# A change to a kernel

A Trainium2 kernel in raw Bass. Each change is traced through the code before it is run; then its result is given, and at the end why.

## The inputs

From the reference program:

~~~python
D_MODEL = 1024
BATCH = 1
SEQ = 256
DEPTH = 1
HEAD_DIM = D_MODEL // 8
DN_HEADS = 4
DN_DK = HEAD_DIM
DN_DV = HEAD_DIM
DN_CONV = 4
DN_CHUNK = 64
FOX_HEADS = 4
FOX_HD = HEAD_DIM
FOX_BLOCK = 128
MOE_EXPERTS = 32
MOE_TOPK = 4
MOE_FF = D_MODEL
MOE_BLOCK = 128
SWIGLU_LIMIT = 7.0
SWIGLU_ALPHA = 1.702
N_MOD = 6
RMS_EPS = 1e-6
L2_EPS = 1e-6
DN_QKV = DN_HEADS * (2 * DN_DK + DN_DV)
DN_W = DN_HEADS * DN_DV
FOX_W = FOX_HEADS * FOX_HD
IN_SIZES = (DN_QKV, DN_W, DN_HEADS, DN_HEADS, 3 * FOX_W, FOX_HEADS, D_MODEL, D_MODEL)
N_IN = sum(IN_SIZES)
kernel_name = "hybrid_deltanet_fox_moe_adaln"
_drawn_inputs = setup_inputs
def setup_inputs(seed: int = 0) -> dict:
    key = jax.random.key(seed)
    ks = jax.random.split(key, 24)
    f32 = jnp.float32
    nrm = jax.random.normal
    x = nrm(ks[0], (BATCH, SEQ, D_MODEL), f32)
    c = nrm(ks[1], (BATCH, D_MODEL), f32)
    w_ada = nrm(ks[2], (DEPTH, D_MODEL, N_MOD * D_MODEL), f32) * (0.5 * D_MODEL ** -0.5)
    b_ada = 0.02 * nrm(ks[3], (DEPTH, N_MOD * D_MODEL), f32)
    g_norm1 = 1.0 + 0.02 * nrm(ks[4], (DEPTH, D_MODEL), f32)
    w_in = nrm(ks[5], (DEPTH, D_MODEL, N_IN), f32) * D_MODEL ** -0.5
    conv_w = nrm(ks[6], (DEPTH, DN_CONV, DN_QKV), f32) * DN_CONV ** -0.5
    a_log = jnp.log(jax.random.uniform(ks[7], (DEPTH, DN_HEADS), f32, 1.0, 16.0))
    dt = jnp.exp(jax.random.uniform(ks[8], (DEPTH, DN_HEADS), f32, math.log(1e-3), math.log(1e-1)))
    dt_bias = jnp.log(jnp.expm1(dt))
    g_onorm = 1.0 + 0.02 * nrm(ks[9], (DEPTH, DN_DV), f32)
    b_fgate = jax.random.uniform(ks[10], (DEPTH, FOX_HEADS), f32, 1.0, 4.0)
    w_o_delta = nrm(ks[11], (DEPTH, DN_W, D_MODEL), f32) * DN_W ** -0.5
    w_o_fox = nrm(ks[12], (DEPTH, FOX_W, D_MODEL), f32) * FOX_W ** -0.5
    w_out = nrm(ks[13], (DEPTH, D_MODEL, D_MODEL), f32) * D_MODEL ** -0.5
    g_norm2 = 1.0 + 0.02 * nrm(ks[14], (DEPTH, D_MODEL), f32)
    w_router = nrm(ks[15], (DEPTH, D_MODEL, MOE_EXPERTS), f32) * D_MODEL ** -0.5
    b_router = 0.01 * nrm(ks[16], (DEPTH, MOE_EXPERTS), f32)
    w_gate_up = nrm(ks[17], (DEPTH, MOE_EXPERTS, D_MODEL, 2 * MOE_FF), f32) * D_MODEL ** -0.5
    b_gate_up = 0.01 * nrm(ks[18], (DEPTH, MOE_EXPERTS, 2 * MOE_FF), f32)
    w_down = nrm(ks[19], (DEPTH, MOE_EXPERTS, MOE_FF, D_MODEL), f32) * MOE_FF ** -0.5
    b_down = 0.01 * nrm(ks[20], (DEPTH, MOE_EXPERTS, D_MODEL), f32)
    g_final = 1.0 + 0.02 * nrm(ks[21], (D_MODEL,), f32)
    return {"x": x, "c": c, "w_ada": w_ada, "b_ada": b_ada, "g_norm1": g_norm1, "w_in": w_in,
            "conv_w": conv_w, "a_log": a_log, "dt_bias": dt_bias, "g_onorm": g_onorm, "b_fgate": b_fgate,
            "w_o_delta": w_o_delta, "w_o_fox": w_o_fox, "w_out": w_out, "g_norm2": g_norm2,
            "w_router": w_router, "b_router": b_router, "w_gate_up": w_gate_up, "b_gate_up": b_gate_up,
            "w_down": w_down, "b_down": b_down, "g_final": g_final}
def setup_inputs(seed=0):
    import zlib
    import numpy as np
    out = dict(_drawn_inputs(seed))
    spreads = {}
    factors = {'g_norm1': 2.874,
     'g_onorm': 4.882,
     'b_gate_up': 55.644,
     'b_down': 64.0,
     'g_final': 7.412,
     'g_norm2': 6.842,
     'b_router': 7.585}
    for name, (base, spread) in spreads.items():
        noise = np.random.default_rng([zlib.crc32(name.encode()), seed]).standard_normal(out[name].shape)
        drawn = base * np.exp(spread * noise) if base else spread * noise
        out[name] = __import__('jax').numpy.asarray(drawn.astype(out[name].dtype))
    for name, factor in factors.items():
        out[name] = (out[name] * factor).astype(out[name].dtype)
    return out
~~~

## The kernel

This version passes the check below. Parts that the changes do not touch are left out, as marked.

~~~python
from contextlib import ExitStack
import concourse.bass as bass
from concourse import mybir
F32 = mybir.dt.float32
U32 = mybir.dt.uint32
F32R = mybir.dt.float32r
ALU = mybir.AluOpType
ACT = mybir.ActivationFunctionType
AX = mybir.AxisListType
P = 128
BIG = 1e30
def mask_columns():
# ... lines 13 to 25 left out
def layer_kernel(nc, x, c, w_ada, b_ada, g_norm1, w_in, conv_w, a_log, dt_bias, g_onorm, b_fgate,
                 w_o_delta, w_o_fox, w_out, g_norm2, w_router, b_router, w_gate_up, b_gate_up,
                 w_down, b_down, g_final, kept_masks, early_masks, out):
    T, D = x.shape[1], x.shape[2]
    KD = D // P
    TT = T // P
    HD = g_onorm.shape[1]
    H = a_log.shape[1]
    CH = 64
# ... lines 35 to 44 left out
    UNIT = 2048
# ... lines 46 to 55 left out
    with ExitStack() as ctx:
# ... lines 57 to 65 left out
        ps = ctx.enter_context(nc.psum_tensor("ps", [P, 8, 512], F32))
# ... lines 67 to 69 left out
        def S(name):
            if name not in sems:
                sems[name] = ctx.enter_context(nc.semaphore(name))
            return sems[name]
        flat = ring[:, :, :].rearrange("p u n -> p (u n)")
        def arena(at, n):
            return flat[:, NSTREAM * UNIT + at:NSTREAM * UNIT + at + n]
        def keep(at, n):
            return kept[:, at:at + n]
        def arena_r(name, at, n):
            return rounded(name, ring_at + 4 * (NSTREAM * UNIT + at), n)
# ... lines 81 to 113 left out
        x1sq = keep(3072, 1024).rearrange("p (t n) -> p t n", t=TT)
        run_rows = keep(o + 2793, 512)
        mod_rows = keep(8704, 512)
        small_t = keep(9216, 256)
        fox_e0 = keep(0, 512).rearrange("p (h n) -> p h n", h=H)
        fox_e1 = keep(512, 1024).rearrange("p (h n) -> p h n", h=H)
        fox_p0 = keep(1536, 512).rearrange("p (h n) -> p h n", h=H)
        fox_p1 = arena(10240, 1024).rearrange("p (h n) -> p h n", h=H)
        fox_pt0 = keep(0, 1024).rearrange("p (h n) -> p h n", h=H)
        fox_pt1 = keep(1024, 512).rearrange("p (h n) -> p h n", h=H)
        gates = arena(0, 4096).rearrange("p (m n) -> p m n", n=T)
        zT = arena(4096, 1024).rearrange("p (m n) -> p m n", n=T)
        qkv = arena(8192, 3072).rearrange("p (m n) -> p m n", n=T)
        qn, kn, vT = qkv[:, 0:4, :], qkv[:, 4:8, :], qkv[:, 8:12, :]
# ... lines 128 to 134 stand in the diff
        attn_t = arena(21504, 1024).rearrange("p (t h n) -> p t h n", t=TT, h=H)
        tmp = arena(22528, 2048)
        Lm = arena(5120, 1024).rearrange("p (t h n) -> p t h n", t=TT, h=H)
        Mm = arena(6144, 1024).rearrange("p (t h n) -> p t h n", t=TT, h=H)
        Rm = arena(7168, 1024).rearrange("p (t h n) -> p t h n", t=TT, h=H)
        Xm = arena(16384, 1024).rearrange("p (t h n) -> p t h n", t=TT, h=H)
        Um = arena(17408, 1024).rearrange("p (t h n) -> p t h n", t=TT, h=H)
        dec_l = arena(22528, 1024).rearrange("p (t h n) -> p t h n", t=TT, h=H)
        dec_a = arena(23552, 1024).rearrange("p (t h n) -> p t h n", t=TT, h=H)
        u_sb = dec_l
        w_t = dec_a
        state = Lm[:, 0]
        vnew = Mm
        o_sb = Rm
        exg = keep(o + 1257, 1024).rearrange("p (h n) -> p h n", h=H)
        oaT_hi_r = arena_r("oaT_hi", 9216, 1024).rearrange("p (h n) -> p h n", h=H)
        oaT_lo_r = arena_r("oaT_lo", 8192, 1024).rearrange("p (h n) -> p h n", h=H)
        obT_hi_r = arena_r("obT_hi", 10240, 1024).rearrange("p (h n) -> p h n", h=H)
        obT_lo_r = arena_r("obT_lo", 11264, 1024).rearrange("p (h n) -> p h n", h=H)
        def km(name):
            a, w = KEPT[name]
            return masks_kept[:, a:a + w]
        def em(name, w=None):
            a, w0 = EARLY[name]
            return masks_early[:, a:a + (w or w0)]
        ident = km("ident")
# ... lines 161 to 168 left out
        y8, ab8, e8, u8, l8, g8 = [sm(16).rearrange("p (t h) -> p t h", t=TT) for _ in range(6)]
        ea = sm(4)
        cums = sm(48).rearrange("p (a t h) -> p a t h", a=3, t=TT)
        bx = sm(8).rearrange("p (t h) -> p t h", t=TT)
        kdf = sm(8).rearrange("p (t h) -> p t h", t=TT)
        eg = sm(16).rearrange("p (h n) -> p h n", h=H)
# ... lines 175 to 183 left out
        lg, part, chosen = [sm(64).rearrange("p (t e) -> p t e", t=TT) for _ in range(3)]
# ... lines 185 to 192 left out
        wsmall = arena(21412, KD * 12).rearrange("p (k c) -> p k c", k=KD)
        wsmall_lo_r = arena_r("wsmall_lo", 21520 + KD * 12, KD * 12).rearrange("p (k c) -> p k c", k=KD)
        wsmall_hi_r = arena_r("wsmall_hi", 21520, KD * 12).rearrange("p (k c) -> p k c", k=KD)
        rstd = gt2_row[:, 0:256]
        BCVEC = {"c": 0, "b_ada": KD, "g1": 7 * KD, "g2": 8 * KD, "conv": 9 * KD, "go": 9 * KD + 48}
        vrows = tmp[:, 0:P]
# ... lines 199 to 212 left out
        def bank(b, a=0, n=512):
            return ps[:, b, a:a + n]
# ... lines 215 to 222 left out
        def ada_part(part, ks=range(KD)):
# ... lines 224 to 279 left out
        def _(sp):
            def stream(n):
# ... lines 282 to 290 left out
                dst = unit_sb(n)
                if view:
                    dst = dst.rearrange(view[0], **view[1])
                sp.dma_start(dst, src).then_inc(S(f"slot_in{n % NSTREAM}"), 16)
# ... lines 295 to 302 left out
            for dst, src in ((alog_b, a_log[0]), (dt_b, dt_bias[0]), (fg_b, b_fgate[0]), (brout, b_router[0])):
                sp.dma_start(dst, src.partition_broadcast(P)).then_inc(S("narrow_in"), 16)
# ... lines 305 to 384 left out
            def last_by_need(I, i):
# ... lines 386 to 393 left out
                for half, sem in enumerate((S("dn_last_in0"), S("dn_last_in1"))):
                    at = 4 * UNIT + half * UNIT
                    sp.dma_start(flat[:, at:at + UNIT].rearrange("p (k n) -> p k n", k=2),
                                 rows[:, 2 * half:2 * half + 2, :]).then_inc(sem, 16)
# ... lines 398 to 419 left out
            for t, d, step in ((0, 0, 3), (0, 1, 5), (1, 1, 6)):
                cols = slice(512 * d, 512 * d + 512)
                sp.wait_ge(S("norm_steps"), step)
                sp.dma_start(out[0, t * P:(t + 1) * P, cols], x2[:, t, cols]).then_inc(S("out_done"), 16)
        @block.tensor
        def _(pe):
            def mm(dst, lhsT, rhs, start, stop):
                return pe.matmul(dst, lhsT, rhs, start=start, stop=stop, skip_group_check=True)
            pe.wait_ge(S("small_in"), 112)
            pe.transpose(bank(7, 0, 121), vrows[0:121, :], ident[0:121, 0:121]).then_inc(S("vecs_t"), 1)
# ... lines 430 to 442 left out
            def mod_transposes(part, b):
                pe.wait_ge(S("mod_rows_sb"), part + 1)
# ... lines 445 to 457 left out
            def ada_over_rows(part, b):
                pe.wait_ge(S("ada_added"), sums_before(part, KD))
# ... lines 460 to 485 left out
            def chunk_pairs(banks, a, b):
                for t in range(TT):
                    for h in range(H):
                        for r in range(2):
                            rows = slice(r * CH, r * CH + CH)
                            toks = slice(t * P + r * CH, t * P + r * CH + CH)
                            last = mm(ps[rows, banks[t], h * P + r * CH:h * P + r * CH + CH], a[:, h, toks],
# ... lines 493 to 495 left out
            def three_passes(dst, stat, mov, k):
                for i, (a, b) in enumerate(((0, 0), (0, 1), (1, 0))):
                    last = mm(dst, stat[a], mov[b], k == 0 and i == 0, k == KD - 1 and i == 2)
# ... lines 499 to 504 left out
            def project_split(name, u, ms):
# ... lines 506 to 514 left out
                for m in ms:
                    cols = slice(m * P, (m + 1) * P)
                    pe.wait_ge(S("split_lo"), 2 * ns + (2 if name == "fv" else m + 1))
                    for k in range(KD):
                        if name == "fv":
                            last = three_passes(bank(b, m * T, T), (hT_hi_r[:, k, cols], hT_lo_r[:, k, cols]),
                                                (hi[:, k, :], lo[:, k, :]), k)
                        else:
                            last = three_passes(bank(b, m * T, T), (hi[:, k, cols], lo[:, k, cols]),
# ... lines 524 to 527 left out
            def project(name, u, ms=(0, 1)):
                n = nproj[0]
                b = n % 2
                if (name, u) in SPLIT:
                    last = project_split(name, u, ms)
                    if ms[-1] == 1:
                        last.then_inc(S("unit_used"), 1)
                        nproj[0] += 1
                    return
                w = unit_arrived(pe, name, u).rearrange("p (k n) -> p k n", k=KD)
                if ms[0] == 0 and n >= 2:
                    bank_free(n)
                for m in ms:
                    for k in range(KD):
                        if n == 0 and m == 0 and k % 4 == 0:
                            pe.wait_ge(S("hT_low" if k == 0 else "hT_high"), 1)
                        lhsT, rhs = w[:, k, m * P:(m + 1) * P], hT_first[:, k, :]
                        last = mm(bank(b, m * T, T), lhsT, rhs, k == 0, k == KD - 1)
                if ms[-1] == 1:
                    last.then_inc(S("unit_used"), 1)
                    nproj[0] += 1
            for u in range(6):
                project("dn", u)
            pe.wait_ge(S("hT_split"), 2)
            for k in range(KD):
                last = three_passes(ps[0:12, 2, 0:T], (wsmall_hi_r[:, k, :], wsmall_lo_r[:, k, :]),
                                    (hT_hi_r[:, k, :], hT_lo_r[:, k, :]), k)
            last.then_inc(S("small_ps"), 1)
            project("fqk", 0)
            pe.wait_ge(S("small_t_ready"), 1)
            for t in range(TT):
                last = pe.transpose(bank(2, 256 + 12 * t, 12), small_t[0:12, t * P:(t + 1) * P], ident[0:12, 0:12])
# ... lines 560 to 594 stand in the diff
            pe.wait_ge(S("qk_ss_taken"), 1)
            for t in range(TT):
                for h in range(H):
                    last = pe.transpose(bank((2, 7)[t], h * P, P), kn[:, h, t * P:(t + 1) * P], ident)
            last.then_inc(S("tok_ps"), 1)
            pe.wait_ge(S("dec_ready"), 1)
            pe.wait_ge(S("decay_acts"), 4)
            for t in range(TT):
# ... lines 603 to 608 stand in the diff
            chunk_pairs((2, 7), kn, kn).then_inc(S("pairs_ps"), 1)
            pe.wait_ge(S("tok_taken"), 2)
            pe.wait_ge(S("unit_qk"), 1)
            chunk_pairs((3, 4), kn, qn).then_inc(S("pairs_ps"), 1)
            project("z", 1)
            mod_transposes(1, 6)
            pe.wait_ge(S("X1_ready"), 1)
            for t in range(TT):
                for h in range(H):
                    last = pe.transpose(bank((2, 7)[t], h * P, P), Xm[:, t, h, :], ident)
            last.then_inc(S("U1_ps"), 1)
            project("gates", 0)
            pe.wait_ge(S("mod_cols_taken"), 2)
            pe.wait_ge(S("attn_ready"), 1)
            for s in range(1, LEVELS):
# ... lines 624 to 630 left out
                project("gates", s, (0,))
# ... lines 632 to 637 left out
                if s == 1:
                    for h in range(H):
                        last = mm(bank((2, 7)[h // 2], (h % 2) * T, T), fqk[:, h, P:T], fqk[:, H + h, :], True, True)
                    last.then_inc(S("fox_ps"), 1)
                if s == 2:
                    for h in range(H):
                        last = mm(bank(2, h * P, P), fqk[:, h, 0:P], fqk[:, H + h, 0:P], True, True)
                    last.then_inc(S("fox_ps"), 1)
                if s == 4:
                    pe.wait_ge(S("fox_p_ready"), 1)
                    for h in range(H):
                        pe.transpose(bank((2, 7)[h // 2], (h % 2) * T, P), fox_p0[:, h, :], ident)
                        last = pe.transpose(bank((2, 7)[h // 2], (h % 2) * T + P, P), fox_p1[:, h, 0:P], ident)
                    last.then_inc(S("fox_ps"), 1)
                if s == 5:
                    for h in range(H):
                        last = pe.transpose(bank(2, h * P, P), fox_p1[:, h, P:T], ident)
                    last.then_inc(S("fox_ps"), 1)
                project("gates", s, (1,))
# ... lines 657 to 666 left out
            for h in range(H):
                b = 5 + h // 2
                mm(bank(b, (h % 2) * T, T), fv[:, 0, h * P:(h + 1) * P], fox_pt0[:, h, :], True, False)
                last = mm(bank(b, (h % 2) * T + P, P), fv[:, 1, h * P:(h + 1) * P], fox_pt1[:, h, :], False, True)
# ... lines 671 to 674 left out
            def split_products(dst, name, u, ms, nk, mov_hi, mov_lo, hi_wait, lo_wait, early=()):
# ... lines 676 to 678 left out
                cols = [slice((m * P) % (UNIT // nk), (m * P) % (UNIT // nk) + P) for m in ms]
                begun = False
                for ks in (early, [k for k in range(nk) if k not in early]):
                    for j, c in enumerate(cols):
                        half = c.start // (UNIT // nk // 2)
                        if name == "w_out":
                            pe.wait_ge(S("out_lo"), 2 * u + 1 + half)
                        else:
                            pe.wait_ge(S("split_lo"), 2 * n + 1 + half)
# ... lines 688 to 709 left out
            for n in range(NCH):
# ... lines 711 to 729 left out
                elif n % 2:
                    cols = rows if n == 1 else slice(0, P)
# ... lines 732 to 772 left out
            for g in range(4):
# ... lines 774 to 782 left out
                if g == 1:
                    pe.wait_ge(S("lpart_ready"), 1)
                    mm(bank(5, 384, E), km("ones"), lpart, True, True).then_inc(S("lconst_ps"), 1)
# ... lines 786 to 800 left out
            mm(bank(4, E, E), km("ones"), chosen[:, 0, :], False, True).then_inc(S("route_ps"), 1)
            mm(bank(5, 320, E), km("ones"), chosen[:, 0, :], True, False)
            mm(bank(5, 320, E), km("ones"), chosen[:, 1, :], False, True).then_inc(S("route_ps"), 1)
# ... lines 804 to 952 left out
        def _(act):
            chain = [0]
            def link(ins):
                chain[0] += 1
                ins.then_inc(S("act_chain"), 1)
                act.wait_ge(S("act_chain"), chain[0])
# ... lines 959 to 971 left out
            A(tmp, xTf, ACT.Square).then_inc(S("xsq_ready"), 1)
            act.wait_ge(S("xss_ps"), 1)
            link(A(rstd, bank(5, 0, T), ACT.Ln, scale=1.0 / D, bias=km("rms_eps")))
            A(rstd, rstd, ACT.Exp, scale=-0.5).then_inc(S("rstd_ready"), 1)
            def split_hi(n, m):
                name, u = SPLIT[n]
                w = unit_arrived(act, name, u).rearrange("p (k n) -> p k n", k=split_rows(n))
                cols = split_half(n, m)
# ... lines 980 to 994 left out
                elif prev is not None:
                    if m == 0 and name != "fv" and SPLIT[prev][0] != "fv":
# ... lines 997 to 999 left out
                A(hi_buf_r(n)[:, :, cols], w[:, :, cols], ACT.Copy).then_inc(S("split_hi"), 1)
# ... lines 1001 to 1007 left out
            A(hT_hi_r, hT_first, ACT.Copy).then_inc(S("hT_hi_ready"), 1)
# ... lines 1009 to 1013 left out
            def take(name, u):
                n = nproj[0]
                nproj[0] += 1
                ahead = n - WHOLE + 2
                if 2 <= ahead < BEFORE_GATES:
                    split_hi(ahead, 0)
                    split_hi(ahead, 1)
                if name == "dn":
                    return
                act.wait_ge(S("unit_used"), USED_AT[(name, u)])
                src = bank(n % 2).rearrange("p (m n) -> p m n", m=2)
                f = {"z": ACT.Silu, "gates": ACT.Sigmoid}.get(name, ACT.Copy)
                if name == "fv":
                    dst = fv[:, :, 256 * u:256 * u + 256]
                else:
                    dst = {"fqk": fqk, "z": zT, "gates": gates}[name][:, 2 * u:2 * u + 2, :]
                A(dst, src, f).then_inc(S("proj_taken"), 1)
            def silu_qkv(u):
                act.wait_ge(S("conv_ready"), u + 1)
                return A(qkv[:, 2 * u:2 * u + 2, :], qkv[:, 2 * u:2 * u + 2, :], ACT.Silu)
            for u in range(6):
                take("dn", u)
            act.wait_ge(S("small_ps"), 1)
            A(small_t[0:12, :], ps[0:12, 2, 0:T], ACT.Copy).then_inc(S("small_t_ready"), 1)
            for u in range(3):
                silu_qkv(u)
            take("fqk", 0)
            act.wait_ge(S("decay_steps"), 1)
            A(beta, s12[:, :, 0:4], ACT.Sigmoid).then_inc(S("decay_acts"), 1)
# ... lines 1043 to 1063 stand in the diff
            last.then_inc(S("qk_ss_taken"), 1)
            act.wait_ge(S("qk_ss_taken"), 1)
# ... lines 1066 to 1079 stand in the diff
                split_hi(n, 0)
                split_hi(n, 1)
            take("gates", 0)
            for s in range(1, LEVELS):
                act.wait_ge(S("R_ps"), s)
                A(Rm[:, 0], bank(2).rearrange("p (h n) -> p h n", h=H), ACT.Copy)
                A(Rm[:, 1], bank(7).rearrange("p (h n) -> p h n", h=H), ACT.Copy).then_inc(S("R_ready"), 1)
                split_hi(BEFORE_GATES + s + 1, 0)
                if s == 3:
                    act.wait_ge(S("fox_max_ready"), 1)
                    for t in range(TT):
                        for h in range(H):
                            p = (fox_p0, fox_p1)[t][:, h, :]
                            last = A(p, p, ACT.Exp, bias=fmax[:, t, h:h + 1], accum_out=fsum[:, t, h:h + 1])
                    last.then_inc(S("fox_exp"), 1)
                if s == 4:
                    act.wait_ge(S("fox_ps"), 3)
                    A(fox_pt0[:, 0:2, :], ps[:, 2, :].rearrange("p (h n) -> p h n", h=2), ACT.Copy)
                    A(fox_pt0[:, 2:4, :], ps[:, 7, :].rearrange("p (h n) -> p h n", h=2), ACT.Copy).then_inc(
                        S("fox_pt_ready"), 1)
                if s == 5:
                    act.wait_ge(S("fox_ps"), 4)
                    A(fox_pt1, bank(2).rearrange("p (h n) -> p h n", h=H), ACT.Copy).then_inc(S("fox_pt_ready"), 1)
                take("gates", s)
                split_hi(BEFORE_GATES + s + 1, 1)
            act.wait_ge(S("uw_ps"), 1)
            A(u_sb[CH:P, 0], ps[CH:P, 2, :].rearrange("p (h n) -> p h n", h=H), ACT.Copy)
            A(u_sb[:, 1], bank(7).rearrange("p (h n) -> p h n", h=H), ACT.Copy).then_inc(S("uw_taken"), 1)
            act.wait_ge(S("uw_ps"), 2)
            A(w_t, ps[:, 3:5, :].rearrange("p t (h n) -> p t h n", h=H), ACT.Copy).then_inc(S("uw_taken"), 1)
            act.wait_ge(S("fox_ps"), 5)
            A(obT_hi_r, ps[:, 5:7, :].rearrange("p b (h n) -> p (b h) n", h=2), ACT.Copy).then_inc(
# ... lines 1112 to 1121 left out
            take("gates", LEVELS)
            split_unit("wo_fox", 1)
            take("gates", LEVELS + 1)
            split_unit("wo_delta", 0)
            for t in range(TT):
                act.wait_ge(S("o_ps"), t + 1)
                for h in range(H):
                    last = A(u_sb[:, t, h, :], bank(3 + t, h * P, P), ACT.Square,
# ... lines 1130 to 1133 left out
            A(oss, oss, ACT.Sqrt, scale=1.0 / HD, bias=km("rms_eps")).then_inc(S("oss_ready"), 1)
            A(ssum[:, 0:1], km("rms_eps"), ACT.Sqrt)
            split_unit("w_out", 0)
            for j in range(2):
                act.wait_ge(S("oaT_raw"), j + 1)
                A(oaT_hi_r[:, 2 * j:2 * j + 2, :], zT[:, 2 * j:2 * j + 2, :], ACT.Copy).then_inc(S("oaT_hi_ready"), 1)
            split_unit("w_out", 1)
            def take_merged(g):
                ms = slice(2 * g, 2 * g + 2)
                act.wait_ge(S("merged_raw"), g + 1)
                A(merged_hi_r[:, ms, :], gates[:, ms, :], ACT.Copy).then_inc(S("merged_hi_ready"), 1)
# ... lines 1145 to 1151 left out
            def take_h2tok(t, b):
                dst = h2tok[:, t, 512 * b:512 * b + 512].rearrange("s (k p) -> s p k", k=4)
# ... lines 1154 to 1172 left out
            A(gt2_row.rearrange("p (b n) -> p b n", b=2), ps[:, 6:8, :], ACT.Copy).then_inc(S("gt2_taken"), 1)
            act.wait_ge(S("top_ready"), 1)
            for t in range(TT):
                last = A(top8[:, t, 0:TOPK], top8[:, t, 0:TOPK], ACT.Exp, bias=ssum[:, t:t + 1],
# ... lines 1177 to 1184 left out
            def expert(i, par, more):
# ... lines 1186 to 1193 left out
                A(act_t_last if par == 0 and not more else act_t, bank(7), ACT.Copy).then_inc(S("act_t_ready"), 1)
# ... lines 1195 to 1206 left out
            A(ssum[:, 0:1], km("rms_eps"), ACT.Sqrt)
            def square(t, d):
                return A(x2sq[:, t, 512 * d:512 * d + 512], bank(2 * t + d), ACT.Square,
# ... lines 1210 to 1222 left out
                    S("root_ready"), 1)
            act.wait_ge(S("norm_steps"), 4)
            link(A(x2[:, 1, 0:512], x2[:, 1, 0:512], ACT.Copy, scale=oss[:, 1, 1:2]))
            act.dma_start(out[0, P:2 * P, 0:512], x2[:, 1, 0:512]).then_inc(S("out_done"), 16)
            act.wait_ge(S("out_done"), 32 * TT)
        @block.vector
        def _(dve):
            chain = [0]
            def link(ins):
                chain[0] += 1
                ins.then_inc(S("dve_chain"), 1)
                dve.wait_ge(S("dve_chain"), chain[0])
            TTn, TS, STT, CP = dve.tensor_tensor, dve.tensor_scalar, dve.scalar_tensor_tensor, dve.tensor_copy
            xTf = xT.rearrange("p k n -> p (k n)")
# ... lines 1237 to 1242 stand in the diff
            dve.wait_ge(S("rstd_ready"), 1)
            link(TTn(hT_first, xT, rstd.unsqueeze(1).to_broadcast([P, KD, T]), ALU.mult))
            S_mod = [0]
            def take_mod(part, b):
                dve.wait_ge(S("mod_cols_ps"), part + 1)
                m = mod[:, 16 * part:16 * part + 16].rearrange("p (i s) -> p i s", i=4)
                src = bank(b).rearrange("p (s i r) -> p i s r", s=4, i=4)[:, :, :, 0]
                bb = vec("b_ada", 16 * part, 16).rearrange("p (i s) -> p i s", i=4)
                ins = TTn(m, src, bb, ALU.add)
                if part > 0:
                    runs = bank(5, 0, 256).rearrange("p (u k s r) -> p s u k r", u=2, k=2, s=2)[:, :, :, :, 0]
                    if part == 1:
                        link(CP(run_vecs[:, 0:6, :], bank(5, 256, 64).rearrange("p (k r) -> p r k", k=4)[:, 0:6, :]))
                    dst = (B2_runs, A2_runs)[part - 1].rearrange("p (s u k) -> p s u k", s=2, u=2)
                    add = run_vecs[:, 2 * part - 2:2 * part, :].rearrange("p s (u k) -> p s u k", u=2)
                    ins = TTn(dst, runs, add, ALU.add)
                ins.then_inc(S("mod_cols_taken"), 1)
                dve.wait_ge(S("mod_cols_taken"), part + 1)
            def take_mod_rows(part, b):
                if part in SUMMED:
                    dve.wait_ge(S("ada_summed"), SUMMED.index(part) + 1)
                else:
                    dve.wait_ge(S("unit_used"), USED_AT[(f"ada{part}", KD - 1)])
                CP(mod_rows, bank(b)).then_inc(S("mod_rows_sb"), 1)
            take_mod_rows(0, 4)
            take_mod(0, 6)
            ins = STT(A1, mod[:, 8:16], 1.0, vec("g1", 0, KD), ALU.add, ALU.mult)
            ins.then_inc(S("A1_ready"), 1)
            dve.wait_ge(S("A1_ready"), 1)
            for k in range(4):
                last = TS(hT_first[:, k, :], hT_first[:, k, :], A1[:, k:k + 1], mod[:, k:k + 1], ALU.mult, ALU.add)
            last.then_inc(S("hT_low"), 1)
            dve.wait_ge(S("hT_hi_ready"), 1)
            TTn(hT_lo_r, hT_first, hT_hi_r.bitcast(F32), ALU.subtract).then_inc(S("hT_split"), 1)
            dve.wait_ge(S("wsmall_in"), 32)
            link(CP(wsmall_hi_r, wsmall))
            TTn(wsmall_lo_r, wsmall, wsmall_hi_r.bitcast(F32), ALU.subtract).then_inc(S("hT_split"), 1)
            def add_rows(part, k):
                n = UNIT_AT[(f"ada{part}", k)]
                w = unit_sb(n)
                dve.wait_ge(S(f"slot_in{n % NSTREAM}"), 16 * (n // NSTREAM + 1))
                if k == 0:
                    last = TS(w, w, vec("c", k), None, ALU.mult)
                else:
                    dve.wait_ge(S("ada_added"), sums_before(part, k))
                    last = STT(w, w, vec("c", k), unit_sb(UNIT_AT[(f"ada{part}", k - 1)]), ALU.mult, ALU.add)
                last.then_inc(S("ada_added"), 1)
            for u in range(6):
                dve.wait_ge(S("unit_used"), USED_AT[("dn", u)])
                for back in range(4):
                    for m in (2 * u, 2 * u + 1):
                        w = vec("conv", 12 * (3 - back) + m)
                        drawn = bank(u % 2, (m % 2) * T, T - back)
                        if back == 0:
                            last = TS(qkv[:, m, :], drawn, w, None, ALU.mult)
                        else:
                            last = STT(qkv[:, m, back:T], drawn, w, qkv[:, m, back:T], ALU.mult, ALU.add)
# ... lines 1300 to 1302 left out
                if u >= 3:
                    add_rows(1, u - 3)
            add_rows(1, 3)
            dve.wait_ge(S("conv_ready"), 6)
            dve.wait_ge(S("small_ps"), 2)
            ins = CP(s12, bank(2, 256, 24).rearrange("p (t c) -> p t c", t=TT))
            ins.then_inc(S("decay_steps"), 1)
            dve.wait_ge(S("decay_steps"), 1)
            dve.wait_ge(S("narrow_in"), 80)
            TTn(y8[:, :, 0:4], s12[:, :, 4:8], dt_b.unsqueeze(1).to_broadcast([P, TT, H]), ALU.add)
            link(STT(y8[:, :, 4:8], s12[:, :, 8:12], -1.0, fg_b.unsqueeze(1).to_broadcast([P, TT, H]),
                     ALU.mult, ALU.subtract))
            STT(ab8, y8, -1.0, y8, ALU.mult, ALU.max).then_inc(S("decay_steps"), 1)
            dve.wait_ge(S("decay_acts"), 2)
            ins = TS(u8, e8, 1.0, None, ALU.add)
            ins.then_inc(S("decay_steps"), 1)
            dve.wait_ge(S("decay_steps"), 3)
            link(STT(ab8, u8, 1.0, e8, ALU.subtract, ALU.subtract))
            link(dve.reciprocal(g8, u8))
            link(TTn(g8, g8, ab8, ALU.mult))
            link(STT(y8, y8, 0.0, g8, ALU.max, ALU.subtract))
            dve.wait_ge(S("decay_acts"), 3)
            link(TTn(y8, y8, l8, ALU.add))
            STT(g8[:, :, 0:4], y8[:, :, 0:4], -1.0, ea.unsqueeze(1).to_broadcast([P, TT, H]), ALU.mult, ALU.mult)
# ... lines 1327 to 1348 stand in the diff
                r = tmp[:, half * 1024:(half + 1) * 1024]
                if half == 0:
                    STT(v, v, SCALE, r, ALU.mult, ALU.mult).then_inc(S("unit_qk"), 1)
                else:
                    TTn(v, v, r, ALU.mult).then_inc(S("unit_qk"), 1)
            dve.wait_ge(S("unit_qk"), 2)
            dve.wait_ge(S("cums_ps"), 2)
            for t in range(TT):
                for h in range(H):
                    row = bank(3 + h // 2, (h % 2) * T + t * P, P)
                    STT(dec_l[:, t, h, :], row, cums[:, 0, t, h:h + 1], em("outside_strict"), ALU.subtract, ALU.add)
# ... lines 1360 to 1365 stand in the diff
            link(TTn(bx, bx, beta, ALU.mult))
            def per_head(dst, b, f):
                return TTn(dst, bank(b).rearrange("p (h n) -> p h n", h=H), f.unsqueeze(2).to_broadcast([P, H, P]),
                           ALU.mult)
            dve.wait_ge(S("tok_ps"), 1)
            for t in range(TT):
                per_head(kbx[:, t], (2, 7)[t], bx[:, t, :])
                last = per_head(kd[:, t], (2, 7)[t], kdf[:, t, :])
            last.then_inc(S("tok_taken"), 1)
            dve.wait_ge(S("tok_ps"), 2)
            for t in range(TT):
                last = per_head(vb[:, t], 3 + t, beta[:, t, :])
            last.then_inc(S("tok_taken"), 1)
            take_mod_rows(1, 5)
            dve.wait_ge(S("pairs_ps"), 1)
            dve.wait_ge(S("decay_acts"), 6)
            for t in range(TT):
                for h in range(H):
                    last = STT(Lm[:, t, h, :], bank((2, 7)[t], h * P, P), beta[:, t, h:h + 1], dec_l[:, t, h, :],
                               ALU.mult, ALU.mult)
            link(last)
            def level(s):
                for t in range(TT):
                    last = TTn(Mm[:, t], Lm[:, t], em(f"level{s}").unsqueeze(1).to_broadcast([P, H, P]), ALU.mult)
                return last
            link(level(0))
            for t in range(TT):
                last = TTn(Xm[:, t], ident.unsqueeze(1).to_broadcast([P, H, P]), Mm[:, t], ALU.subtract)
# ... lines 1394 to 1397 left out
            for t in range(TT):
                last = TTn(attn_t[:, t], bank(3 + t).rearrange("p (h n) -> p h n", h=H), dec_a[:, t], ALU.mult)
            last.then_inc(S("attn_ready"), 1)
            TTn(qn, qn, exg, ALU.mult).then_inc(S("qd_ready"), 1)
            take_mod(1, 6)
            dve.wait_ge(S("U1_ps"), 1)
            CP(Um[:, 0], bank(2).rearrange("p (h n) -> p h n", h=H))
            CP(Um[:, 1], bank(7).rearrange("p (h n) -> p h n", h=H)).then_inc(S("U_ready"), 1)
            for k in range(2):
                add_rows(2, k)
            for s in range(1, LEVELS):
# ... lines 1409 to 1412 left out
                TTn(Um, Um, ps[:, 5:7, :].rearrange("p t (h n) -> p t h n", h=H), ALU.subtract).then_inc(
                    S("U_ready"), 1)
                if s < LEVELS - 1:
                    dve.wait_ge(S("RX_ps"), s)
                    TTn(Xm, Xm, ps[:, 3:5, :].rearrange("p t (h n) -> p t h n", h=H), ALU.subtract).then_inc(
# ... lines 1418 to 1420 left out
                if s == 1:
                    dve.wait_ge(S("fox_ps"), 1)
                    for j, b in enumerate((2, 7)):
                        last = STT(fox_p1[:, 2 * j:2 * j + 2, :], bank(b).rearrange("p (h n) -> p h n", h=2), SCALE,
                                   fox_e1[:, 2 * j:2 * j + 2, :], ALU.mult, ALU.subtract)
                    last.then_inc(S("fox_s_taken"), 1)
                if s == 2:
                    dve.wait_ge(S("fox_ps"), 2)
                    STT(fox_p0, bank(2).rearrange("p (h n) -> p h n", h=H), SCALE, fox_e0, ALU.mult,
                        ALU.subtract).then_inc(S("fox_s_taken"), 1)
# ... lines 1431 to 1439 left out
                if s == 3:
# ... lines 1441 to 1443 left out
                    TTn(fox_p1, fox_p1, fsum[:, 1, :].unsqueeze(2).to_broadcast([P, H, T]), ALU.mult).then_inc(
                        S("fox_p_ready"), 1)
            def take_yb(g):
                dve.wait_ge(S("yb_ps"), g + 1)
                gb_ms = gates[:, 8 + 2 * g:10 + 2 * g, :]
                TTn(gb_ms, bank(g % 2).rearrange("p (m n) -> p m n", m=2), gb_ms, ALU.mult).then_inc(S("yb_taken"), 1)
# ... lines 1450 to 1452 left out
            CP(vnew[0:CH, 0], ps[0:CH, 2, :].rearrange("p (h n) -> p h n", h=H)).then_inc(S("vnew_ready"), 1)
            dve.wait_ge(S("uw_taken"), 1)
            for n in range(NCH):
                t, r = n // 2, (n % 2) * CH
                rows = slice(r, r + CH)
                if n > 0:
                    dve.wait_ge(S("ws_ps"), n)
                    TTn(vnew[rows, t], u_sb[rows, t], ps[rows, 2, :].rearrange("p (h n) -> p h n", h=H),
                        ALU.subtract).then_inc(S("vnew_ready"), 1)
                if n == 0:
                    add_rows(2, 6)
                if n < NCH - 1:
# ... lines 1465 to 1472 left out
                    if n == 0:
                        dve.wait_ge(S("obT_hi_ready"), 1)
                        TTn(obT_lo_r, ps[:, 5:7, :].rearrange("p b (h n) -> p (b h) n", h=2),
                            obT_hi_r.bitcast(F32), ALU.subtract).then_inc(S("obT_ready"), 1)
# ... lines 1477 to 1494 left out
            for j in range(2):
                hs = slice(2 * j, 2 * j + 2)
                dve.wait_ge(S("oaT_hi_ready"), j + 1)
                TTn(oaT_lo_r[:, hs, :], zT[:, hs, :], oaT_hi_r[:, hs, :].bitcast(F32), ALU.subtract).then_inc(
# ... lines 1499 to 1502 left out
            def out_lo(u):
# ... lines 1504 to 1506 left out
                for m in range(2):
                    cols = split_half(n, m)
                    dve.wait_ge(S("split_hi"), 2 * n + m + 1)
                    TTn(lo_r[:, :, cols], lo[:, :, cols], hi_buf_r(n)[:, :, cols].bitcast(F32),
                        ALU.subtract).then_inc(S("out_lo"), 1)
            out_lo(0)
            dve.wait_ge(S("bias_split"), 5)
            for g in range(4):
# ... lines 1515 to 1520 left out
                TTn(gates[:, ms, :], gates[:, ms, :], gates[:, 8 + 2 * g:10 + 2 * g, :], ALU.add).then_inc(
                    S("merged_raw"), 1)
                dve.wait_ge(S("merged_hi_ready"), g + 1)
                TTn(merged_lo_r[:, ms, :], gates[:, ms, :], merged_hi_r[:, ms, :].bitcast(F32),
                    ALU.subtract).then_inc(S("merged_ready"), 1)
            out_lo(1)
            out_lo(2)
            for g in range(4):
                dve.wait_ge(S("out_ps"), g + 1)
                for m in (2 * g, 2 * g + 1):
                    STT(xT[:, m, :], bank((5, 6, 7, 4)[g], (m % 2) * T, T), mod[:, 16 + m:17 + m],
                        xT[:, m, :], ALU.mult, ALU.add).then_inc(S("x1_ready"), 1)
                if g == 0:
# ... lines 1534 to 1536 left out
                    dve.tensor_reduce(lpart, wrout_runs.rearrange("p k e -> p e k"), AX.X, ALU.add).then_inc(
                        S("lpart_ready"), 1)
                    CP(gt2b, mod[:, 40:48].unsqueeze(2).to_broadcast([P, KD, P])).then_inc(S("gt2b_ready"), 1)
                if g == 1:
                    dve.wait_ge(S("lconst_ps"), 1)
                    TTn(lconst, bank(5, 384, E), brout, ALU.add).then_inc(S("lconst_taken"), 1)
                if g == 2:
                    dve.wait_ge(S("ss_half"), 1)
                    TS(x1_eps, x1_ss[:, :, 0], 1.0 / D, EPS, ALU.mult, ALU.add).then_inc(S("x1_eps_ready"), 1)
            dve.wait_ge(S("logits_ps"), 1)
            CP(small_t, bank(5, 0, T)).then_inc(S("logits_t_ready"), 1)
# ... lines 1548 to 1561 left out
            dve.tensor_reduce(chosen, picks.rearrange("p t j e -> p t e j"), AX.X, ALU.add).then_inc(
# ... lines 1563 to 1568 left out
            def weigh_choices():
# ... lines 1570 to 1574 left out
                dve.tensor_reduce(gate_w, picks.rearrange("p t j e -> p t e j"), AX.X, ALU.add).then_inc(
# ... lines 1576 to 1582 left out
                CP(rounds_u, rounds_f).then_inc(S("rounds_ready"), 1)
# ... lines 1584 to 1587 left out
                TTn(ypair, ypair, gt2_row, ALU.mult).then_inc(S("bdown_ready"), 1)
# ... lines 1589 to 1609 left out
            def activate(I, i, par, more):
# ... lines 1611 to 1616 left out
                STT(up_a, up_a, 1.0, gate_a, ALU.add, ALU.mult).then_inc(S("up_done"), 1)
                dve.wait_ge(S("up_done"), e + 1)
                dve.wait_ge(S("sig_ready"), e + 1)
                TTn(gate_a, up_a, sig_a, ALU.mult).then_inc(S("act_ready"), 1)
# ... lines 1621 to 1635 left out
            def take_scat(I):
                dve.wait_ge(S("scat_ps"), I + 1)
                CP(scat, bank(7, 0, T)).then_inc(S("scat_ready"), 1)
# ... lines 1639 to 1651 left out
            def one_round(q):
# ... lines 1653 to 1655 left out
                if first:
                    dve.wait_ge(S("route_ps"), 2)
                    CP(counts, bank(5, 320, E)).then_inc(S("slots_taken"), 1)
# ... lines 1659 to 1668 left out
            def later_round(q):
                dve.wait_ge(S("scattered"), q * PAIRS)
                TS(posm, posm, -float(SLOTS), None, ALU.add).then_inc(S("posm_moved"), 1)
# ... lines 1672 to 1677 left out
            TS(x1_eps, x1_ss[:, :, 0], 1.0 / D, EPS, ALU.mult, ALU.add).then_inc(S("x1_eps_ready"), 1)
            TTn(x2[:, 1, 0:512], bank(2), flat[:, 0:512], ALU.mult).then_inc(S("norm_steps"), 1)
            def normed(t, d):
                cols = slice(512 * d, 512 * d + 512)
# ... lines 1682 to 1690 left out
        def _(pool):
            def split_lo(n):
# ... lines 1693 to 1695 left out
                for m in range(2):
                    cols = split_half(n, m)
                    pool.wait_ge(S("split_hi"), 2 * n + m + 1)
                    pool.tensor_tensor(lo_r[:, :, cols], lo[:, :, cols], hi_buf_r(n)[:, :, cols].bitcast(F32),
                                       ALU.subtract).then_inc(S("split_lo"), 1)
# ... lines 1701 to 1705 left out
            for half in range(2):
                hi, lo = slice(64 * half, 64 * half + E), slice(64 * half + E, 64 * half + 2 * E)
                pool.tensor_copy(bias_r[hi], bias_raw[hi]).then_inc(S("bias_split"), 1)
                pool.tensor_tensor(bias_r[lo], bias_raw[lo], bias_hi_r[lo].bitcast(F32), ALU.subtract).then_inc(
# ... lines 1710 to 1761 left out
~~~

## The check

Each version is built for the chip and then run in the instruction-level simulator with its race detector on. The run must end, and the outputs must be finite and agree with the reference within bounds. A version can fail by a data race, a semaphore race, a deadlock, NaN or inf, wrong values, a read of memory that it has not written, or a refusal by the build. The simulator fills memory that was never written with NaN and refuses most reads of bytes that still belong to an earlier tile.

## Change 1, to the kernel above

~~~diff
--- before.py
+++ after.py
@@ -128,7 +128,9 @@
         fqk = arena(11264, 2048).rearrange("p (m n) -> p m n", n=T)
         fv = arena(13312, 1024).rearrange("p (t n) -> p t n", t=TT)
         masks_early = arena(14336, NEARLY)
-        gb = arena(16384, 2048).rearrange("p (t h n) -> p t h n", t=TT, h=2 * H)
+        head_sel_r = arena_r("head_sel", 16384, 2 * H * P).rearrange("p (h n) -> p h n", h=2 * H)
+        cum_rows_hi_r = arena_r("cum_rows_hi", 17408, 512)
+        cum_rows_lo_r = arena_r("cum_rows_lo", 17920, 512)
         kbx = arena(18432, 1024).rearrange("p (t h n) -> p t h n", t=TT, h=H)
         vb = arena(19456, 1024).rearrange("p (t h n) -> p t h n", t=TT, h=H)
         kd = arena(20480, 1024).rearrange("p (t h n) -> p t h n", t=TT, h=H)
@@ -560,35 +562,37 @@
             last.then_inc(S("small_ps"), 1)
             project("fqk", 1)
             project("fqk", 2)
+            for half in range(2):
+                pe.wait_ge(S("qk_sq_ready"), half + 1)
+                if half == 0:
+                    pe.wait_ge(S("decay_steps"), 1)
+                for h in range(H):
+                    last = mm(bank((2, 7, 5, 6)[2 * half + h // 2], (h % 2) * T, T), km("ones"),
+                              tmp[:, half * 1024 + h * T:half * 1024 + (h + 1) * T], True, True)
+                last.then_inc(S("qk_ss_ps"), 1)
+            project("fqk", 3)
             pe.wait_ge(S("early_in"), 16)
             pe.wait_ge(S("decay_steps"), 4)
+            pe.wait_ge(S("qk_ss_taken"), 1)
+            for t in range(TT):
+                mm(ps[0:2 * H, 7, t * P:(t + 1) * P], g8[:, t, :], em("cum_chunk"), True, True)
+            mm(ps[0:2 * H, 7, T:2 * T], g8[:, 0, :], em("cum_all_ones", 2 * P), True, False)
+            mm(ps[0:2 * H, 7, T + P:2 * T], g8[:, 1, :], em("cum_all_ones", P), False, True).then_inc(
+                S("cum_rows_ps"), 1)
             for t in range(TT):
                 mm(bank(2, 288 + 8 * t, 8), em("cum_chunk"), g8[:, t, :], True, True)
                 mm(bank(2, 304 + 8 * t, 8), em("suffix_chunk"), g8[:, t, :], True, True)
             mm(bank(2, 320, 8), em("cum_all_ones", P), g8[:, 0, :], True, True)
             mm(bank(2, 328, 8), em("cum_all_ones", P), g8[:, 1, :], True, False)
             mm(bank(2, 328, 8), km("ones"), g8[:, 0, :], False, True).then_inc(S("cums_ps"), 1)
-            pe.wait_ge(S("decay_steps"), 5)
-            for h in range(H):
-                for t in range(TT):
-                    last = mm(bank(3 + h // 2, (h % 2) * T + t * P, P), gb[:, t, h, :], em("cum_chunk"), True, True)
-            last.then_inc(S("cums_ps"), 1)
-            for h in range(H):
-                mm(bank(5 + h // 2, (h % 2) * T, T), gb[:, 0, H + h, :], em("cum_all_ones", 2 * P), True, False)
-                last = mm(bank(5 + h // 2, (h % 2) * T + P, P), gb[:, 1, H + h, :], em("cum_all_ones", P), False, True)
-            last.then_inc(S("cums_ps"), 1)
-            for half in range(2):
-                pe.wait_ge(S("qk_sq_ready"), half + 1)
-                if half == 0:
-                    pe.wait_ge(S("cums_taken"), 1)
-                else:
-                    pe.wait_ge(S("rowF_taken"), 1)
+            pe.wait_ge(S("cum_rows_split"), 1)
+            for part in range(2):
                 for h in range(H):
-                    last = mm(bank((2, 7, 5, 6)[2 * half + h // 2], (h % 2) * T, T), km("ones"),
-                              tmp[:, half * 1024 + h * T:half * 1024 + (h + 1) * T], True, True)
-                last.then_inc(S("qk_ss_ps"), 1)
-                if half == 0:
-                    project("fqk", 3)
+                    dst = bank(3 + 2 * part + h // 2, (h % 2) * T, T)
+                    sel, cols = head_sel_r[0:2 * H, part * H + h, :], slice(part * T, (part + 1) * T)
+                    mm(dst, sel, cum_rows_hi_r[0:2 * H, cols], True, False)
+                    last = mm(dst, sel, cum_rows_lo_r[0:2 * H, cols], False, True)
+                last.then_inc(S("cums_ps"), 1)
             project("fv", 0)
             project("fv", 1)
             pe.wait_ge(S("unit_qk"), 2)
@@ -603,6 +607,7 @@
                 for h in range(H):
                     last = pe.transpose(bank(3 + t, h * P, P), vT[:, h, t * P:(t + 1) * P], ident)
             last.then_inc(S("tok_ps"), 1)
+            pe.wait_ge(S("rowF_taken"), 1)
             ada_over_rows(1, 5)
             project("z", 0)
             pe.wait_ge(S("tok_taken"), 1)
@@ -1043,21 +1048,17 @@
             for u in range(3, 5):
                 silu_qkv(u)
             link(silu_qkv(5))
+            for half in range(2):
+                A(tmp[:, half * 1024:(half + 1) * 1024],
+                  qkv[:, 4 * half:4 * half + 4, :].rearrange("p h n -> p (h n)"), ACT.Square).then_inc(
+                    S("qk_sq_ready"), 1)
             act.wait_ge(S("decay_steps"), 2)
             A(ea, alog_b, ACT.Exp)
             A(e8, ab8, ACT.Exp, scale=-1.0).then_inc(S("decay_acts"), 1)
             take("fqk", 1)
             act.wait_ge(S("decay_steps"), 3)
             A(l8, u8, ACT.Ln).then_inc(S("decay_acts"), 1)
-            for half in range(2):
-                A(tmp[:, half * 1024:(half + 1) * 1024],
-                  qkv[:, 4 * half:4 * half + 4, :].rearrange("p h n -> p (h n)"), ACT.Square).then_inc(
-                    S("qk_sq_ready"), 1)
             take("fqk", 2)
-            act.wait_ge(S("cums_ps"), 2)
-            link(A(exg.rearrange("p (b h) n -> p b (h n)", b=2), ps[:, 3:5, :], ACT.Exp))
-            A(eg, exg[:, :, CH - 1:T:CH], ACT.Copy).then_inc(S("decay_acts"), 1)
-            take("fqk", 3)
             act.wait_ge(S("qk_ss_ps"), 2)
             for i, b in enumerate((2, 7, 5, 6)):
                 last = A(tmp[:, i * 512:(i + 1) * 512], bank(b), ACT.Ln, bias=km("rms_eps"))
@@ -1066,14 +1067,18 @@
             for half in range(2):
                 dst = tmp[:, half * 1024:(half + 1) * 1024]
                 A(dst, dst, ACT.Exp, scale=-0.5).then_inc(S("qk_rstd"), 1)
-            take("fv", 0)
-            take("fv", 1)
+            take("fqk", 3)
+            act.wait_ge(S("cums_ps"), 2)
+            link(A(exg.rearrange("p (b h) n -> p b (h n)", b=2), ps[:, 3:5, :], ACT.Exp))
+            A(eg, exg[:, :, CH - 1:T:CH], ACT.Copy).then_inc(S("decay_acts"), 1)
             act.wait_ge(S("cums_taken"), 1)
             link(A(bx, cums[:, 0, :, 0:H], ACT.Exp))
             A(kdf, cums[:, 1, :, 0:H], ACT.Exp).then_inc(S("decay_acts"), 1)
+            take("fv", 0)
             act.wait_ge(S("dec_ready"), 1)
             A(dec_l, dec_l, ACT.Exp, scale=-1.0)
             A(dec_a, dec_a, ACT.Exp).then_inc(S("decay_acts"), 1)
+            take("fv", 1)
             take("z", 0)
             take("z", 1)
             for n in range(BEFORE_GATES, BEFORE_GATES + 2):
@@ -1237,6 +1242,7 @@
             dve.wait_ge(S("vecs_t"), 1)
             link(CP(vecs, bank(7, 0, 121)))
             CP(cb, vecs[:, 0:KD].unsqueeze(2).to_broadcast([P, KD, 32])).then_inc(S("cb_ready"), 1)
+            CP(head_sel_r[0:2 * H], ident[0:2 * H, 0:2 * H].unsqueeze(2).to_broadcast([2 * H, 2 * H, P]))
             dve.wait_ge(S("x_t"), 2)
             CP(xTf[:, 0:1024].rearrange("p (b n) -> p b n", b=2), ps[:, 0:2, :]).then_inc(S("xT_half"), 1)
             dve.wait_ge(S("xsq_ready"), 1)
@@ -1327,22 +1333,16 @@
             ins = TS(g8[:, :, 4:8], y8[:, :, 4:8], -1.0, None, ALU.mult)
             ins.then_inc(S("decay_steps"), 1)
             dve.wait_ge(S("decay_steps"), 4)
-            CP(gb, g8.unsqueeze(3).to_broadcast([P, TT, 2 * H, P])).then_inc(S("decay_steps"), 1)
+            for k in (4, 5):
+                add_rows(1, k)
+            dve.wait_ge(S("cum_rows_ps"), 1)
+            link(CP(cum_rows_hi_r[0:2 * H], ps[0:2 * H, 7, :]))
+            TTn(cum_rows_lo_r[0:2 * H], ps[0:2 * H, 7, :], cum_rows_hi_r[0:2 * H].bitcast(F32), ALU.subtract).then_inc(
+                S("cum_rows_split"), 1)
             dve.wait_ge(S("cums_ps"), 1)
             ins = CP(cums.rearrange("p a t h -> p (a t h)"), bank(2, 288, 48))
             ins.then_inc(S("cums_taken"), 1)
             dve.wait_ge(S("cums_taken"), 1)
-            dve.wait_ge(S("cums_ps"), 3)
-            for h in range(H):
-                b, a = 5 + h // 2, (h % 2) * T
-                STT(fox_e0[:, h, :], bank(b, a, P), cums[:, 2, 0, H + h:H + h + 1], em("fox_outside"),
-                    ALU.subtract, ALU.add)
-                last = STT(fox_e1[:, h, :], bank(b, a, T), cums[:, 2, 1, H + h:H + h + 1], em("fox_open", 2 * P),
-                           ALU.subtract, ALU.add)
-            last.then_inc(S("rowF_taken"), 1)
-            for k in range(4, KD):
-                add_rows(1, k)
-            dve.wait_ge(S("rowF_taken"), 1)
             for half in range(2):
                 dve.wait_ge(S("qk_rstd"), half + 1)
                 v = qkv[:, 4 * half:4 * half + 4, :].rearrange("p h n -> p (h n)")
@@ -1360,6 +1360,17 @@
                     last = STT(dec_a[:, t, h, :], row, cums[:, 0, t, h:h + 1], em("outside_incl_t"),
                                ALU.subtract, ALU.subtract)
             last.then_inc(S("dec_ready"), 1)
+            dve.wait_ge(S("cums_ps"), 3)
+            for h in range(H):
+                b, a = 5 + h // 2, (h % 2) * T
+                STT(fox_e0[:, h, :], bank(b, a, P), cums[:, 2, 0, H + h:H + h + 1], em("fox_outside"),
+                    ALU.subtract, ALU.add)
+                last = STT(fox_e1[:, h, :], bank(b, a, T), cums[:, 2, 1, H + h:H + h + 1], em("fox_open", 2 * P),
+                           ALU.subtract, ALU.add)
+            last.then_inc(S("rowF_taken"), 1)
+            for k in (6, 7):
+                add_rows(1, k)
+            dve.wait_ge(S("rowF_taken"), 1)
             dve.wait_ge(S("decay_acts"), 4)
             dve.wait_ge(S("decay_acts"), 5)
             dve.wait_ge(S("decay_acts"), 1)
~~~

### Trace

1. Hunks in order.
- Layout: `gb` (arena 16384..18432) gives way to float32r `head_sel_r` (16384..17408, [P,8,128]), `cum_rows_hi_r` (17408..17920) and `cum_rows_lo_r` (17920..18432).
- PE: the q/k square sums (banks 2, 7, 5, 6) move ahead of the cums. New row matmuls go into `ps[0:8, 7]` and increment `cum_rows_ps`. Selector matmuls into banks 3 to 6 wait on `cum_rows_split`.
- PE: `rowF_taken` wait before `ada_over_rows(1, 5)`.
- ACT: the Squares move earlier; the exg block leaves.
- ACT: exg block, `take("fqk", 3)` and `take("fv", ·)` are reordered.
- DVE: new copy into `head_sel_r`.
- DVE: hi/lo split of bank 7; the `gb` copy, with the fifth `decay_steps` increment, is removed; `add_rows(1, 4..5)`.
- DVE: the fox_e block moves after `dec_ready`; `add_rows(1, 6..7)`.

2. Square sums, first writes. Half 0 writes all of banks 2 and 7, half 1 banks 5 and 6. Do earlier readers of bank 2 finish first? DVE's `CP(s12, bank(2, 256, 24))` gives `decay_steps` 1, which PE waits for at half 0. ACT's `small_t` copy was awaited through `small_t_ready`. Bank 6's reader `take_mod(0, 6)` and the `vecs` copy of bank 7 come before `hT_split`, behind DVE's own waits, and PE holds `hT_split` 2. ACT's Ln of bank 5 gives `rstd_ready`, then DVE, then `hT_split`. The Squares follow `link(silu_qkv(5))`, so qkv is complete. These writes are ordered.

3. Is `qk_ss_taken` enough for the new bank 7 and bank 2 writes? ACT runs four Ln over (2, 7, 5, 6), then `last.then_inc(S("qk_ss_taken"), 1)`. PE has `pe.wait_ge(S("qk_ss_taken"), 1)` before the row matmuls. That wait also covers the selector writes into banks 5 and 6. Bank 4's reader `take_mod_rows(0, 4)` precedes `hT_split`. Closed.

4. Deadlock run.
- PE needs `qk_sq_ready` 1 and 2 after fqk 2. ACT issues the Squares after `take("fqk", 0)`, `decay_steps` 1 and `conv_ready` 6, none of which needs later PE work.
- ACT then waits for `decay_steps` 2 and 3 (DVE, needing `decay_acts` 2), takes fqk 1 and 2, and waits for `qk_ss_ps` 2, already issued.
- `project("fqk", 3)` needs the bank of fqk 1 free, and its split halves come from an earlier `take`. The `ahead` arithmetic is left out, but the order of takes is unchanged.
- DVE reaches `decay_steps` 4 after `decay_acts` 3. PE then gives `cum_rows_ps` 1 and `cums_ps` 1. DVE gives `cum_rows_split`; PE gives `cums_ps` 2 and 3.
- ACT: `qk_rstd` 1 and 2, fqk 3, exg (`decay_acts` 4), kdf (5), `take("fv", 0)`, `dec_ready`, Exp (6).
- `project("fv", 1)` needs fqk 3 taken, done before ACT's `cums_ps` wait. `project("z", 0)` needs fv 0 taken, which follows `cums_taken`.
- DVE gives `dec_ready` after `unit_qk` 2 and `cums_ps` 2, then `rowF_taken`, then ada sums 6 and 7 for `ada_over_rows(1, 5)`.
No cycle appears. The `decay_acts` order 1 to 6 is unchanged, and the only printed wait on `decay_steps` 5 is removed with its increment. `add_rows(1, k)` reads unit k−1 and runs 0..7 in order, so the streamed slots that sums 6 and 7 free are released later. Whether the `dn`/`z` stream needs them sooner rests on lines left out. PE consumes ada part 1 only at `ada_over_rows`, before z 0, at the same place as before.

5. Values and written-bits in bank 7. t=0 writes columns 0..128 and t=1 columns 128..256, both start=True: `g8[:, t, :].T @ cum_chunk` gives [8,128]. The third matmul writes 256..512 with start=True. The Trainium skill, PSUM — Partial Sum Buffer, says first_mm clears bits and not data over the bank's quadrant, so columns 0..256 keep their data. The fourth adds on 384..512, whose bits the third set. All 512 columns on partitions 0..8 are written before DVE's copy. The selector `head_sel[k, h, :] = ident[k, h]` makes `sel.T @ rows` broadcast row h on 128 partitions. Part 0, h=0: bank 3, columns 0..256, rows columns 0..256. Part 1, h=3: bank 6, columns 256..512, head 7, rows columns 256..512. Each pair closes before the next start. This reproduces the old `gb` products, with hi plus lo restoring precision.

6. Bank 7 readers against later writers. DVE's split waits for `cum_rows_ps` 1. Meanwhile PE writes only bank 2. The next bank 7 write is the kn transpose, after `cum_rows_split`. The lo subtraction follows `link(CP(cum_rows_hi_r...))`. The kn transpose into bank 2 follows `unit_qk` 2, issued after DVE waited for `cums_taken`. Ordered.

7. `head_sel_r` is written with no increment. Is PE's read ordered? Later linked DVE instructions, such as `link(TTn(hT_first, ...))`, and finally `cum_rows_split` come behind it on the same queue, and PE waits on that. Its source `ident` was awaited by PE (`small_in` 112) before the transpose that gave `vecs_t`. Arena elements 16384..17408 are now written at the kernel's start; whether an earlier buffer from lines 81 to 113 occupies them is left out. `Xm` and `Um` reuse the range later, behind `pairs_ps`, which PE raises after the selector matmuls. Float32r outputs on DVE match the form of `CP(wsmall_hi_r, wsmall)`; both matmul operands are float32r starting at partition 0.

8. Banks 3 and 4: ACT's exg read against DVE's `row` reads. ACT: `act.wait_ge(S("cums_ps"), 2)`, then Exp of `ps[:, 3:5, :]` on all partitions. DVE: `unit_qk` 2, `cums_ps` 2, then `row = bank(3 + h // 2, ...)`. Before the change ACT's linked exg preceded the `qk_rstd` increments, and DVE waited for `qk_rstd` 2 before the rows, so ACT's read was done. Now ACT increments `qk_rstd` first and reads banks 3:5 afterwards. DVE's waits before the rows are `cum_rows_ps`, `cums_ps` 1, `cums_taken`, `qk_rstd`, `unit_qk`, `cums_ps` 2. `decay_acts` 4 is awaited only after `rowF_taken`. ACT waits on `dec_ready` only after exg. No line orders the two, and both are released by the same increment, `cums_ps` 2. The Trainium skill, PSUM — Partial Sum Buffer, states that two engines on one bank and quadrant collide, ScalarE read with VectorE read included. This is an unordered PSUM bank conflict.

9. Remaining places. `dec_l` is `tmp[:, 0:1024]`; its writes follow `unit_qk` 2, so r is consumed. The vT transposes into banks 3 and 4 wait for `dec_ready` and `decay_acts` 4. The removed half-1 `rowF_taken` wait is replaced before `ada_over_rows(1, 5)`, protecting bank 5, and also bank 6 for `mod_transposes(1, 6)`. DVE's bank 5 and 6 reads follow ACT's Ln through `cums_ps` 3. These close.

10. Weighing. Counts, values and write orderings hold on the printed lines. The one open fault is step 8: ACT and DVE read banks 3 and 4 with no ordering on any schedule, since the `qk_rstd` edge moved ahead of the exg read. The early `head_sel_r` write is an unverified lesser risk. The forecast is a data race by PSUM bank conflict; a pass would need the detector to ignore read-against-read on a bank.

Verdict before the run: it fails with a data race (chance of passing: 30 in 100).

### Result

The version failed with a data race.

~~~text
PsumBankConflict: PSUM bank conflict (core 0): DVE READ(ps) and the earlier Activation READ(ps) both use PSUM bank 3, partitions 0-31, and nothing orders them: the earlier instruction is Activation instruction #62 and engine DVE is only synchronized with Activation instructions through #58.
Prior Instruction I-4410 : ACT Activation wait:S[cums_ps]>=2 out=[dt.float32@kept_set+11306:[[13866, 128], [1, 1024]]] in=[dt.float32@ps_set+1536:[[4096, 128], [1, 1024]], 0, 1, 0] func=ActivationFunctionType.Exp  update:S[act_chain]++1
Current Instruction I-5009 : DVE TensorScalarPtr wait:S[cums_ps]>=2 out=[dt.float32@ring_set+38912:[[40960, 128], [1, 128]]] in=[dt.float32@ps_set+1536:[[4096, 128], [1, 128]], dt.float32@kept_set+10490:[[13866, 128], [1, 1]], dt.float32@ring_set+31232:[[40960, 128], [1, 128]]] op0=AluOpType.subtract reverse0=False op1=AluOpType.add reverse1=False apply_transpose=False is_tensor_scalar_addr=False is_scalar_tensor_tensor=True is_tensor_tensor_scan=False negate_second_output=False 
~~~

## Trying a fix

Step 8 found this. I-4410 is ACT's `exg` Exp of banks 3 and 4; I-5009 is DVE's first `dec_l` row read. DVE knows Activation only through #58, while the Exp is #62. The repair here orders the rows behind the Exp, which the existing `decay_acts` 4 proves.

~~~diff
--- before.py
+++ after.py
@@ -1354,4 +1354,5 @@
             dve.wait_ge(S("unit_qk"), 2)
             dve.wait_ge(S("cums_ps"), 2)
+            dve.wait_ge(S("decay_acts"), 4)
             for t in range(TT):
                 for h in range(H):
~~~

The `eg` copy raises `decay_acts` to 4 after the linked Exp, so every `row` read follows it. ACT reaches that copy after `qk_rstd` 2, `take("fqk", 3)` and `cums_ps` 2, none of which needs `dec_ready`, so no cycle appears. No count changes, and increment 5 follows 4 on ACT. A fault hidden behind this stop, likely in the left-out stream or buffer lines around `add_rows(1, k)`, remains the main risk. Chance of passing: 83 in 100.

The patched version passed the check.

The run confirms that one wait closes the fault and that nothing else stopped the check, though it was not run on a chip. The patch cures the fault: the rows now follow the completed `exg` read. It gives up the overlap of the row reads with that read and with the `eg` copy. DVE's later wait for `decay_acts` 4 adds nothing, as before the patch, since DVE's wait for 5 stands directly after it. The fault called likely in the left-out stream or buffer lines was a guess, and the check showed none.

## Why change 1 failed

The deciding rule comes from the Trainium skill, PSUM — Partial Sum Buffer: two engines on one bank and quadrant collide, read against read included. Before the change, ACT's linked exg read stood ahead of its `qk_rstd` increments, and DVE's wait for the second of them covered it. By that page, a chip can raise `PSUM_COLLISION` and mostly returns wrong data where the reads overlap.

The trace in hindsight. The forecast was right, and step 8 decided it. One detail of step 4 is false, without effect on the verdict: the line `ahead = n - WHOLE + 2` is printed, and the values of `WHOLE` and `BEFORE_GATES` are left out. The result settles step 10's doubt: the detector does report read against read on a bank. The patched version adds one wait and keeps the early `head_sel_r` write, so in the simulator the doubts of step 7 (arena elements 16384..17408) and step 4 (`ahead` arithmetic, the slots that ada sums 6 and 7 free) close. Those points, and step 4's banks for fqk 1, fqk 3 and fv 0, rested on left-out lines.

To carry over. When a change moves a ScalarE or VectorE read of a PSUM bank past a semaphore increment, list every other engine's access to that bank in the same 32-partition quadrants, reads included, and find the wait that still orders the pair. Two readers released by the same TensorE increment are not ordered with each other by it.
